# A change to a kernel

A Trainium2 kernel in raw Bass. Each change is traced through the code before it is run; then its result is given, and at the end why.

## The inputs

From the reference program:

~~~python
D_MODEL = 1024
BATCH = 1
SEQ = 256
DEPTH = 1
N_MEM = 256
D_LRU = D_MODEL // 2
LRU_BLOCKS = 8
LRU_BLOCK_DIM = D_LRU // LRU_BLOCKS
CONV_WIDTH = 4
LRU_C = 8.0
D_ATTN = D_MODEL - D_LRU
ATTN_HEADS = 8
ATTN_HEAD_DIM = D_ATTN // ATTN_HEADS
MOBA_BLOCK = 256
MOBA_TOPK = 3
MOBA_Q_CHUNK = 16
D_IN = 2 * D_LRU + 3 * D_ATTN
CROSS_HEADS = 4
CROSS_HEAD_DIM = D_MODEL // CROSS_HEADS
PEER_KEYS = 128
PEER_EXPERTS = PEER_KEYS * PEER_KEYS
PEER_HEADS = 8
PEER_TOPK = 16
PEER_QDIM = 256
PEER_HALF = PEER_QDIM // 2
PEER_TOKEN_CHUNK = 128
PEER_V_SCALE = 0.5
EPS = 1e-6
NEG = -1e30
kernel_name = "hymba_rglru_moba_peer_block"
_drawn_inputs = setup_inputs
def setup_inputs(seed: int = 0) -> dict:
    key = jax.random.key(seed)
    ks = jax.random.split(key, 32)
    def normal(k, shape, scale):
        return jax.random.normal(k, shape, jnp.float32) * scale
    def gain(k, shape):
        return 1.0 + normal(k, shape, 0.02)
    L = DEPTH
    u_a = jax.random.uniform(ks[8], (L, D_LRU), jnp.float32, minval=0.9, maxval=0.999)
    p_a = u_a ** (1.0 / LRU_C)
    lru_lambda = jnp.log(p_a) - jnp.log1p(-p_a)
    return {
        "x": normal(ks[0], (BATCH, SEQ, D_MODEL), 1.0),
        "mem": normal(ks[1], (BATCH, N_MEM, D_MODEL), 1.0),
        "ln_mix_g": gain(ks[2], (L, D_MODEL)),
        "w_in": normal(ks[3], (L, D_MODEL, D_IN), D_MODEL ** -0.5),
        "conv_w": normal(ks[4], (L, CONV_WIDTH, D_LRU), CONV_WIDTH ** -0.5),
        "conv_b": normal(ks[5], (L, D_LRU), 0.01),
        "lru_wa": normal(ks[6], (L, LRU_BLOCKS, LRU_BLOCK_DIM, LRU_BLOCK_DIM), LRU_BLOCK_DIM ** -0.5),
        "lru_ba": normal(ks[7], (L, D_LRU), 0.01),
        "lru_wx": normal(ks[9], (L, LRU_BLOCKS, LRU_BLOCK_DIM, LRU_BLOCK_DIM), LRU_BLOCK_DIM ** -0.5),
        "lru_bx": normal(ks[10], (L, D_LRU), 0.01),
        "lru_lambda": lru_lambda,
        "gn_lru_g": gain(ks[11], (L, D_LRU)),
        "gn_attn_g": gain(ks[12], (L, D_ATTN)),
        "w_out": normal(ks[13], (L, D_MODEL, D_MODEL), D_MODEL ** -0.5),
        "ln_cross_g": gain(ks[14], (L, D_MODEL)),
        "ln_mem_g": gain(ks[15], (L, D_MODEL)),
        "w_cq": normal(ks[16], (L, D_MODEL, D_MODEL), D_MODEL ** -0.5),
        "w_ck": normal(ks[17], (L, D_MODEL, D_MODEL), D_MODEL ** -0.5),
        "w_cv": normal(ks[18], (L, D_MODEL, D_MODEL), D_MODEL ** -0.5),
        "w_co": normal(ks[19], (L, D_MODEL, D_MODEL), D_MODEL ** -0.5),
        "ln_ffn_g": gain(ks[20], (L, D_MODEL)),
        "peer_wq": normal(ks[21], (L, D_MODEL, PEER_HEADS * PEER_QDIM), D_MODEL ** -0.5),
        "peer_subkeys": normal(ks[22], (L, PEER_HEADS, 2, PEER_KEYS, PEER_HALF), PEER_HALF ** -0.5),
        "peer_u": normal(ks[23], (L, PEER_EXPERTS, D_MODEL), D_MODEL ** -0.5),
        "peer_v": normal(ks[24], (L, PEER_EXPERTS, D_MODEL), PEER_V_SCALE),
        "ln_final_g": gain(ks[25], (D_MODEL,)),
    }
def setup_inputs(seed=0):
    import zlib
    import numpy as np
    out = dict(_drawn_inputs(seed))
    spreads = {}
    factors = {'lru_ba': 8.0,
     'lru_bx': 6.934,
     'gn_lru_g': 2.789,
     'ln_cross_g': 7.406,
     'ln_mem_g': 6.05,
     'ln_final_g': 7.841,
     'ln_ffn_g': 8.0}
    for name, (base, spread) in spreads.items():
        noise = np.random.default_rng([zlib.crc32(name.encode()), seed]).standard_normal(out[name].shape)
        drawn = base * np.exp(spread * noise) if base else spread * noise
        out[name] = __import__('jax').numpy.asarray(drawn.astype(out[name].dtype))
    for name, factor in factors.items():
        out[name] = (out[name] * factor).astype(out[name].dtype)
    return out
~~~

## The kernel

This version passes the check below. Parts that the changes do not touch are left out, as marked.

~~~python
from contextlib import ExitStack
import concourse.bass as bass
from concourse import mybir
F32 = mybir.dt.float32
F32R = mybir.dt.float32r
U32 = mybir.dt.uint32
ALU = mybir.AluOpType
ACT = mybir.ActivationFunctionType
X = mybir.AxisListType.X
ds = bass.ds
P = 128
T, D = 256, 1024
TT, DC = T // P, D // P
LC = 4
HEADS, DH = 8, 64
CHEADS, CDH = 4, 256
PH, TOPK, KEYS = 8, 16, 128
CONV = 4
EPS = 1e-6
NEG = -1e30
LOWEST = -3.0e38
WCOL = 256
PAR = {}
# ... lines 24 to 28 left out
NPAR = _at
UNITS = ([("w_in", WCOL * i, "cols") for i in range(8)] + [("w_in", WCOL * i, "rows") for i in range(8, 10)]
# ... lines 31 to 34 left out
U_LRU, U_GATE, U_Q, U_K, U_V, U_CK, U_CV, U_OUT, U_CQ, U_CO, U_PQ = 0, 2, 4, 6, 8, 10, 14, 18, 22, 26, 30
NU = len(UNITS)
WRAW = 4
POOL_LOW = (U_CQ, U_PQ)
DVE_EVAC = set(range(U_OUT, U_CQ)) | set(range(U_CO, U_PQ))
JPB = 8
GRP = 4
def build(nc, x, mem, par, wa, wx, w, keys_t, u_t, v, g_final, out):
    ctx = ExitStack()
    with ctx:
        base = 16512
        def at(name, off, shape, dt=F32):
            return nc.alloc_sbuf_tensor_at(name, [P] + shape, dt, offset=base + off)
        def sem(name):
            return ctx.enter_context(nc.semaphore(name))
        K = 1024
        act_w = at("act_w", 0, [KEYS, T])
        xr = at("xr", 128 * K, [TT, D])
        xt = at("xt", 136 * K, [DC, 2, T], F32R)
        raw = at("raw", 152 * K, [2, 2, D])
        hl = at("hl", 168 * K, [2, 2, D], F32R)
        hl2 = at("hl2", 128 * K, [2, D], F32R)
        hl3v = at("hl3v", 136 * K, [2, D], F32R)
        oh_i1 = at("oh_i1", 136 * K, [2, GRP, P])
        gfin = at("gfin", 146 * K, [D])
        sqd = at("sqd", 140 * K, [3, GRP, P])
        fin = at("fin", 128 * K, [TT, D])
        m = 184 * K
        ident = at("ident", m, [P]); m += 512
        iota = at("iota", m, [P]); m += 512
        pars = at("pars", m, [NPAR]); m += 288
        ones = at("ones", m, [8]); m += 32
        stat = at("stat", m, [112]); m += 448
        kt3 = at("kt3", m, [3, T]); m += 3 * K
        krow = at("krow", m, [3, TT, P]); m += 3 * K
        oh_at = m
        hl3u = at("hl3u", m, [2, D], F32R)
        oh_i0 = at("oh_i0", m, [2, GRP, P])
        oh_j0 = at("oh_j0", m + 4 * K, [2, GRP, P])
        whl = at("whl", m, [4, 2, T], F32R)
        m += 8 * K
        oh_j1 = at("oh_j1", m, [2, GRP, P])
        cand = at("cand", m, [256])
        candw = at("candw", m + K, [256])
        rwork = at("rwork", m + 2 * K, [P])
        eq = at("eq", m + 2 * K + 512, [2, TOPK, TOPK])
        topv = at("topv", m + 4 * K + 512, [3, TOPK])
        topi = at("topi", m + 4 * K + 704, [3, TOPK], U32)
        posu = at("posu", m + 4 * K + 896, [2, TOPK], U32)
        posf = at("posf", m + 4 * K + 1024, [2, TOPK])
        topf = at("topf", m + 4 * K + 1152, [2, TOPK])
        m += 5 * K + 256
        mask = at("mask", m, [3 * P]); m += 1536
        assert base + m <= 229344
        wraw = at("wraw", 0, [WRAW, DC, WCOL])
        wsp = at("wsp", 32 * K, [2, 2, DC, WCOL], F32R)
        mr = at("mr", 64 * K, [TT, D])
        v_sb = at("v_sb", 64 * K, [TT, 512])
        ya = at("ya", 68 * K, [LC, T])
        memt = at("memt", 72 * K, [DC, 2, T], F32R)
        qct = at("qct", 72 * K, [DC, T])
        keys = at("keys", 80 * K, [2 * PH, KEYS])
        xs = at("xs", 88 * K, [TT, D])
        pbuf = at("pbuf", 88 * K, [2, 512])
# ... lines 99 to 104 left out
        vc = at("vc", 120 * K, [TT, D])
        srow = at("srow", 112 * K, [TT * PH, 2, KEYS])
        cx = at("cx", oh_at, [LC, T + CONV - 1])
        lru = at("lru", 152 * K, [8, LC, T])
        cv_, r_, i_, a_, th_, gel = (lru[:, k] for k in range(6))
        qt, ktt = lru[:, 6], lru[:, 7]
        def flat(ap):
            return ap.rearrange("p a b -> p (a b)")
        bank = [ctx.enter_context(nc.psum_tensor(f"bank{i}", [P, 512], F32)) for i in range(4, 8)]
        acc = ctx.enter_context(nc.psum_tensor("acc", [P, 4, 512], F32))
        SS, RS = 0, 16
        ND = 32
        SP = 48
        QS = 96
        WARM = 104
        GS = 72
# ... lines 121 to 123 left out
        s_w0, s_w0h, s_w0l, s_warm, s_yt = (sem(n) for n in ("s_w0_first", "s_w0_first_high", "s_w0_first_low", "s_warm", "s_y_tile0"))
# ... lines 125 to 136 left out
        s_cl = sem("s_cross_low")
        s_ks, s_ke, s_rt, s_ge, s_gr, s_ktr, s_kte = (sem(n) for n in (
            "s_key_scores", "s_key_rows", "s_routed", "s_gate_exp", "s_gates", "s_key_transposed", "s_key_cols"))
        s_raw = [sem(f"s_raw{i}") for i in range(2)]
        s_uh, s_ul, s_um, s_ua = (sem(n) for n in ("s_u_high", "s_u_low", "s_u_mm", "s_u_gelu"))
        s_oi, s_gi, s_dif, s_ojd, s_oja, s_sqd, s_gm, s_gw = (sem(n) for n in (
            "s_onehot_i", "s_gated_i", "s_differences", "s_onehot_j_dve", "s_onehot_j_act", "s_sq_distance", "s_route_mm", "s_route_mul"))
        s_seed = sem("s_seed")
        s_vh, s_vl, s_Wh, s_Wl, s_vm = (sem(n) for n in ("s_v_high", "s_v_low", "s_a_high", "s_a_low", "s_v_mm"))
        s_fs, s_fv, s_fd, s_fin = (sem(n) for n in ("s_fin_squares", "s_fin_var", "s_fin_dev", "s_fin"))
        def pcol(name, c, n=1):
            o = PAR[name][0] + c
            return pars[:, o:o + n]
        def rows(ap):
            return ap.rearrange("(t p) d -> p t d", p=P)
        wd = {n: a.rearrange("(c p) n -> p c n", p=P) for n, a in w.items()}
        vd = v.rearrange("(i q j) d -> q i j d", i=KEYS, j=2)
        SCB, TRB, OUB = 0, 2, 3
        def wsplit(eng, u):
            if u in POOL_LOW:
                eng.wait_ge(s_wlp, POOL_LOW.index(u) + 1)
            else:
                eng.wait_ge(s_wl, u + 1 - sum(1 for k in POOL_LOW if k < u))
        def wevac(eng, u):
            if u in (U_CQ - 1, U_PQ - 1):
                eng.wait_ge(s_res, TT if u < U_CQ else 2 * TT)
            elif u in DVE_EVAC:
                eng.wait_ge(s_wevd, sum(1 for k in DVE_EVAC - {U_CQ - 1} if k <= u))
            else:
                eng.wait_ge(s_weva, sum(1 for k in range(u + 1) if k not in DVE_EVAC))
        def norm_count(n, t):
            return TT * n + t + 1 + (n > 1)
        def eslot(k, part, second):
            return (hl[:, 0], hl[:, 1], hl2, hl3v if second else hl3u)[k][:, part]
        def oh_i(slot):
            return (oh_i0, oh_i1)[slot // 2][:, slot % 2]
        def oh_j(slot):
            return (oh_j0, oh_j1)[slot // 2][:, slot % 2]
        block = ctx.enter_context(nc.Block())
        @block.sync
        def _(sp):
            for t in range(TT):
                sp.dma_start(xr[:, t], x[P * t:P * t + P, :]).then_inc(s_x[t], 16)
            sp.dma_start(pars[:], par).then_inc(s_par, 16)
            sp.dma_start(wraw[:, 0, 0:4], wd["w_in"][:, 0:4, 0:WCOL]).then_inc(s_w0, 16)
            sp.dma_start(wraw[:, 0, 4:8], wd["w_in"][:, 4:8, 0:WCOL]).then_inc(s_wr[0], 16)
            def unit(u):
                name, c0, _ = UNITS[u]
                if u >= WRAW:
                    wsplit(sp, u - WRAW)
                sp.dma_start(wraw[:, u % WRAW], wd[name][:, :, c0:c0 + WCOL]).then_inc(s_wr[u % WRAW], 16)
            unit(1)
            sp.dma_start(mr[:], rows(mem)).then_inc(s_mem, 16)
            for u in range(2, WRAW):
                unit(u)
            sp.wait_ge(s_const, 7)
            for k, src in enumerate((wa, wx)):
                for half in range(2):
                    q = slice(64 * half, 64 * half + 64)
# ... lines 196 to 201 left out
            for q in range(2):
                sp.dma_start(raw[:, q], u_t[q]).then_inc(s_raw[q], 16)
            with sp.Fori(1, KEYS // 4) as it:
                for q in range(2):
                    sp.wait_ge(s_ul, it * 4 - 4 + 2 * q + 2)
                    sp.dma_start(raw[:, q], u_t[ds(it * 2 + q, 1)].rearrange("o p j d -> (o p) j d")).then_inc(s_raw[q], 16)
            for q in range(2):
                sp.wait_ge(s_ul, KEYS - 4 + 2 * q + 2)
                sp.dma_start(raw[:, q], vd[q]).then_inc(s_raw[q], 16)
            sp.wait_ge(s_um, KEYS)
            sp.dma_start(gfin[:], g_final.rearrange("(o d) -> o d", o=1).broadcast_to([P, D])).then_inc(s_gf, 16)
            with sp.Fori(1, KEYS // 4) as it:
                for q in range(2):
                    sp.wait_ge(s_vl, it * 4 - 4 + 2 * q + 2)
                    sp.dma_start(raw[:, q], vd[ds(it * 2 + q, 1)].rearrange("o i j d -> (o i) j d")).then_inc(s_raw[q], 16)
            for t in range(TT):
                for n in range(2):
                    sp.wait_ge(s_fin, 2 * t + n + 1)
                    sp.dma_start(out[P * t:P * t + P, 512 * n:512 * n + 512], fin[:, t, 512 * n:512 * n + 512]).then_inc(s_out, 16)
            sp.wait_ge(s_out, 2 * 16 * TT)
        @block.gpsimd
        def _(pool):
            nc.gpsimd.memset(bd[:].rearrange("p a b c -> p (a b c)"), 0.0).then_inc(s_const, 1)
            nc.gpsimd.memset(ident[:], 0.0).then_inc(s_pool, 1)
            nc.gpsimd.memset(mask[:], 0.0).then_inc(s_pool, 1)
            pool.wait_ge(s_pool, 2)
            nc.gpsimd.affine_select(out=ident[:], in_=ident[:], compare_op=ALU.not_equal, fill=1.0, base=0,
                                    pattern=[[-1, P]], channel_multiplier=1).then_inc(s_const, 1)
            nc.gpsimd.affine_select(out=mask[:, 0:P], in_=mask[:, 0:P], compare_op=ALU.is_ge, fill=NEG, base=0,
                                    pattern=[[-1, P]], channel_multiplier=1).then_inc(s_const, 1)
            nc.gpsimd.affine_select(out=mask[:, P:3 * P], in_=mask[:, P:3 * P], compare_op=ALU.is_ge, fill=NEG, base=P,
                                    pattern=[[-1, 2 * P]], channel_multiplier=1).then_inc(s_const, 1)
            nc.gpsimd.iota(iota[:], pattern=[[1, P]], base=0, channel_multiplier=0,
                           allow_small_or_imprecise_dtypes=True).then_inc(s_const, 1)
            nc.gpsimd.memset(ones[:], 1.0).then_inc(s_const, 1)
            nc.gpsimd.memset(cx[:, :, 0:CONV - 1], 0.0).then_inc(s_const, 1)
            def add(dst, src):
                return nc.gpsimd.tensor_tensor(dst, dst, src, ALU.add)
            pool.wait_ge(s_gss, 1)
            add(r_[:, 0], r_[:, 1]).then_inc(s_gad, 1)
            add(r_[:, 2], r_[:, 3]).then_inc(s_gad, 1)
            pool.wait_ge(s_gad, 2)
            add(r_[:, 0], r_[:, 2]).then_inc(s_gad, 1)
            for c in range(1, LC):
                pool.wait_ge(s_gss, 1 + c + 1)
                pool.wait_ge(s_gad, 2 + c)
                add(i_[:, 0], i_[:, c]).then_inc(s_gad, 1)
            for u in POOL_LOW:
                pool.wait_ge(s_wh, u + 1)
                nc.gpsimd.tensor_tensor(wsp[:, u % 2, 1], wraw[:, u % WRAW], wsp[:, u % 2, 0].bitcast(F32),
                                        ALU.subtract).then_inc(s_wlp, 1)
            pool.wait_ge(s_kte, 3)
            pool.wait_ge(s_um, KEYS)
            def gate_rows(g, t0, slot):
                pool.wait_ge(s_oi, g + 1)
                nc.gpsimd.tensor_tensor(oh_i(slot), oh_i(slot), kt3[:, 2, ds(t0, GRP)].unsqueeze(2).broadcast_to([P, GRP, P]),
                                        ALU.mult).then_inc(s_gi, 1)
            def differences(t0, seen=None):
                if seen is not None:
                    pool.wait_ge(s_oja, seen)
                nc.gpsimd.tensor_tensor(sqd[:, 0], kt3[:, 1, ds(t0, GRP)].unsqueeze(2).broadcast_to([P, GRP, P]),
                                        iota[:].unsqueeze(1).broadcast_to([P, GRP, P]), ALU.subtract).then_inc(s_dif, 1)
            differences(0)
            with pool.Fori(0, T // GRP // 4 - 1) as it:
                for slot in range(4):
                    gate_rows(it * 4 + slot, it * (4 * GRP) + GRP * slot, slot)
                    if slot == 1:
                        differences(it * (4 * GRP) + 4 * GRP, it * 3 + 1)
            for slot in range(4):
                g = T // GRP - 4 + slot
                gate_rows(g, GRP * g, slot)
        @block.scalar
        def _(act):
            chain = [0]
            def link(ins):
                chain[0] += 1
                ins.then_inc(s_act, 1)
                act.wait_ge(s_act, chain[0])
            def w_high(u):
                act.wait_ge(s_wr[u % WRAW], 16 * (u // WRAW + 1))
                if u >= 2:
                    act.wait_ge(s_wmm, u - 1)
                nc.scalar.activation(wsp[:, u % 2, 0], wraw[:, u % WRAW], ACT.Copy).then_inc(s_wh, 1)
            def unit(u):
                if u + 2 < NU:
                    w_high(u + 2)
                if u in DVE_EVAC:
                    return
                act.wait_ge(s_wmm, u + 1)
                dst = unit_dst(u)
                for k in range(2):
                    last = nc.scalar.activation(dst(k), acc[:, 2 * (u % 2) + k, 0:WCOL], ACT.Copy)
                last.then_inc(s_weva, 1)
            def warm_sqrt():
                nc.scalar.activation(stat[:, WARM + 1:WARM + 2], stat[:, WARM:WARM + 1], ACT.Sqrt)
            def tile_deviation(n, t):
                act.wait_ge(s_var, norm_count(n, t))
                nc.scalar.activation(stat[:, RS + 2 * n + t:RS + 2 * n + t + 1], stat[:, SS + 2 * n + t:SS + 2 * n + t + 1],
                                     ACT.Sqrt).then_inc(s_std, 1)
            def squares(n, t, src, junk):
                nc.scalar.activation(junk[:, t], src[:, t], ACT.Square,
                                     accum_out=stat[:, SS + 2 * n + t:SS + 2 * n + t + 1]).then_inc(s_sq, 1)
            def split0(c0, c1):
                return nc.scalar.activation(wsp[:, 0, 0, c0:c1], wraw[:, 0, c0:c1], ACT.Copy)
            def t_high(k, gain, dst):
                for c in range(DC):
                    if c % 2 == 0:
                        act.wait_ge(s_tr, 4 * k + c // 2 + 1)
                    nc.scalar.activation(dst[:, c, 0], bank[c // 2][:, T * (c % 2):T * (c % 2) + T], ACT.Copy,
                                         scale=pcol(gain, c)).then_inc(s_th, 1)
            def unit_dst(u):
                def cols(dst, u0):
                    return lambda k: dst[:, 2 * (u - u0) + k]
                def token_rows(dst, u0):
                    return lambda k: dst[:, k, WCOL * (u - u0):WCOL * (u - u0) + WCOL]
# ... lines 317 to 344 left out
            for mch in range(LC):
                nc.scalar.activation(cv_[:, mch], cx[:, mch, 0:T], ACT.Identity, scale=pcol("conv_w", mch),
                                     bias=pcol("conv_b", mch)).then_inc(s_cv, 1)
            t_high(1, "ln_mem", memt)
            act.wait_ge(s_spe, 1)
            nc.scalar.activation(stat[:, SP + 4:SP + 8], stat[:, SP:SP + 4], ACT.Exp, scale=-1.0).then_inc(s_spc, 1)
            for u in (2, 3):
                unit(u)
            for mch in range(LC):
                act.wait_ge(s_lg, mch + 1)
                nc.scalar.activation(r_[:, mch], bank[mch][:, 0:T], ACT.Sigmoid, bias=pcol("ba", mch))
                nc.scalar.activation(i_[:, mch], bank[mch][:, T:2 * T], ACT.Sigmoid, bias=pcol("bx", mch)).then_inc(s_sg, 1)
            for u in (4, 5):
                unit(u)
# ... lines 359 to 368 left out
            act.wait_ge(s_b2, 1)
            nc.scalar.activation(th_[:], th_[:], ACT.Sqrt, scale=-1.0).then_inc(s_sqr, 1)
            unit(8)
            def group_high(c):
                src, gain = (a_, "gn_lru") if c < LC else (ya, "gn_attn")
                nc.scalar.activation(mixt[:, c, 0], src[:, c % LC], ACT.Copy, scale=pcol(gain, c % LC)).then_inc(s_gh, 1)
            def softmax_exp(n, scale, widths, src):
                slot = n % 2
                st = ND + 6 * slot
                act.wait_ge(s_mx, n + 1)
                o = 0
                for t, wdt in enumerate(widths):
                    last = nc.scalar.activation(pbuf[:, slot, o:o + wdt], src[:, o:o + wdt], ACT.Exp, scale=scale,
                                                bias=stat[:, st + t:st + t + 1], accum_out=stat[:, st + 2 + t:st + 3 + t])
                    o += wdt
                last.then_inc(s_ex, 1)
            def probs_t(n, cols):
                slot = n % 2
                act.wait_ge(s_pt, n + 1)
                if n >= 2:
                    act.wait_ge(s_pv, n - 1)
                nc.scalar.activation(ptr[:, slot, 0:cols], bank[TRB][:, 0:cols], ACT.Copy).then_inc(s_pe, 1)
            for h in range(HEADS):
# ... lines 392 to 394 left out
                if h == 2:
                    act.wait_ge(s_y, 1)
                    nc.scalar.activation(r_[:], a_[:], ACT.Square).then_inc(s_gss, 1)
                    for c in range(LC):
                        group_high(c)
            for c in range(LC, DC):
                act.wait_ge(s_pve, 2 * (c - LC) + 2)
                group_high(c)
                nc.scalar.activation(i_[:, c - LC], ya[:, c - LC], ACT.Square).then_inc(s_gss, 1)
            unit(U_OUT - 1)
            act.wait_ge(s_var, 5)
            nc.scalar.activation(stat[:, RS + 12:RS + 16], stat[:, SS + 12:SS + 16], ACT.Sqrt).then_inc(s_std, 1)
            def residual_units(u0, n):
                def quarter(t, q):
                    c = QS + 4 * t + q
                    return nc.scalar.activation(xs[:, t, WCOL * q:WCOL * q + WCOL], xr[:, t, WCOL * q:WCOL * q + WCOL],
                                                ACT.Square, accum_out=stat[:, c:c + 1])
# ... lines 412 to 421 left out
            def after_norm(u, k, gain):
                act.wait_ge(s_wr[(u + 2) % WRAW], 16 * ((u + 2) // WRAW + 1))
                act.wait_ge(s_wmm, u + 1)
                nc.scalar.activation(wsp[:, u % 2, 0, 0:4], wraw[:, (u + 2) % WRAW, 0:4], ACT.Copy)
                t_high(k, gain, xt)
                nc.scalar.activation(wsp[:, u % 2, 0, 4:8], wraw[:, (u + 2) % WRAW, 4:8], ACT.Copy).then_inc(s_wh, 1)
            residual_units(U_OUT, 2)
            after_norm(U_CQ - 1, 2, "ln_cross")
            def cross_exp(h):
                n = HEADS + h
                softmax_exp(n, CDH ** -0.5, (T, T), bank[SCB + n % 2])
            def cross_out(h):
                act.wait_ge(s_pv, HEADS + h + 1)
                nc.scalar.activation(oct_[:, 2 * h:2 * h + 2, 0], bank[OUB][:].rearrange("p (c t) -> p c t", c=2),
                                     ACT.Copy).then_inc(s_gh, 1)
# ... lines 437 to 457 left out
            for n in range(8):
                act.wait_ge(s_ks, n + 1)
                nc.scalar.activation(sr[:, n // 4, 512 * (n % 4):512 * (n % 4) + 512], bank[n % 4][:], ACT.Copy).then_inc(s_ke, 1)
            def split_high(k, landed, free, ready, second=False):
                if landed is not None:
                    act.wait_ge(s_raw[k // 2], landed)
                if free is not None:
                    act.wait_ge(*free)
                nc.scalar.activation(eslot(k, 0, second), raw[:, k // 2, k % 2], ACT.Copy).then_inc(ready, 1)
            def gelu(j, k):
                act.wait_ge(s_um, j + 1)
                nc.scalar.activation(act_w[:, ds(j, 1)].rearrange("p o t -> p (o t)"), bank[k % 4][:, 0:T], ACT.Gelu).then_inc(s_ua, 1)
            act.wait_ge(s_pv, HEADS + CHEADS)
            for k in range(4):
                split_high(k, 16 if k % 2 == 0 else None, (s_seed, 1) if k == 2 else None, s_uh)
            base16 = 16 * (KEYS // 4)
            with act.Fori(0, KEYS // JPB - 1) as it:
                for jj in range(JPB):
                    j = it * JPB + jj
                    if jj == JPB - 1:
                        act.wait_ge(s_rt, it + 1)
                    gelu(j, jj)
                    split_high(jj % 4, (it * 2 + (jj // 4 + 2)) * 16 if jj % 2 == 0 else None, (s_um, j + 1), s_uh)
            act.wait_ge(s_rt, TT * PH)
            nc.scalar.activation(krow[:, 2], krow[:, 2], ACT.Exp).then_inc(s_ge, 1)
            for jj in range(JPB):
                j = KEYS - JPB + jj
                if jj < 4:
                    split_high(jj, base16 if jj % 2 == 0 else None, (s_um, j + 1), s_uh)
                elif jj < 7:
                    split_high(jj - 4, base16 + 16 if jj % 2 == 0 else None, (s_um, j + 1), s_vh, second=True)
                gelu(j, jj)
                if 4 <= jj < 7:
                    nc.scalar.activation(kt3[:, jj - 4], bank[jj - 4][:, T:2 * T], ACT.Copy).then_inc(s_kte, 1)
            def onehots(it, n, g, t0, slot, first):
                if not first:
                    act.wait_ge(s_gm, g - 3)
                if slot == 0:
                    act.wait_ge(s_dif, it + 1)
                    last = nc.scalar.activation(sqd[:, 0], sqd[:, 0], ACT.Square)
                for k in range(GRP if slot else 0):
                    last = nc.scalar.activation(sqd[:, slot, k], iota[:], ACT.Square, scale=-1.0, bias=kt3[:, 1, ds(t0 + k, 1)])
                last.then_inc(s_sqd, 1)
                act.wait_ge(s_sqd, n + 1)
                nc.scalar.activation(oh_j(slot), sqd[:, slot], ACT.Relu, scale=-1.0, bias=ones[:, 0:1]).then_inc(s_oja, 1)
            act.wait_ge(s_kte, 3)
            for slot in range(3):
                onehots(0, slot, slot, GRP * slot, slot, True)
            with act.Fori(1, T // GRP // 4) as it:
                for slot in range(3):
                    onehots(it, it * 3 + slot, it * 4 + slot, it * (4 * GRP) + GRP * slot, slot, False)
            def a_high(j, slot):
                nc.scalar.activation(whl[:, slot, 0], act_w[:, ds(j, 1)].rearrange("p o t -> p (o t)"), ACT.Copy).then_inc(s_Wh, 1)
            act.wait_ge(s_gw, T // GRP)
            for k in range(4):
                a_high(k, k)
            split_high(3, None, None, s_vh, second=True)
            with act.Fori(0, KEYS // 4 - 1) as it:
                for k in range(4):
                    split_high(k, (it + 2) * 16 + base16 if k % 2 == 0 else None, (s_vm, it * 4 + (k + 1)), s_vh, second=True)
                    a_high(it * 4 + (k + 4), k)
            warm_sqrt()
            for t in range(TT):
                act.wait_ge(*((s_yt, 1) if t == 0 else (s_vm, KEYS)))
                nc.scalar.activation(xs[:, t].rearrange("p (a n) -> p a n", a=2), acc[:, 2 * t:2 * t + 2, :], ACT.Square,
                                     accum_out=stat[:, SS + t:SS + t + 1]).then_inc(s_fs, 1)
                act.wait_ge(s_fv, t + 1)
                nc.scalar.activation(stat[:, RS + t:RS + t + 1], stat[:, SS + t:SS + t + 1], ACT.Sqrt).then_inc(s_fd, 1)
        @block.vector
        def _(dve):
            V = nc.vector
            chain = [0]
            def link(ins):
                chain[0] += 1
                ins.then_inc(s_dve, 1)
                dve.wait_ge(s_dve, chain[0])
            def w_low(u):
                dve.wait_ge(s_wh, u + 1)
                V.tensor_tensor(wsp[:, u % 2, 1], wraw[:, u % WRAW], wsp[:, u % 2, 0].bitcast(F32), ALU.subtract).then_inc(s_wl, 1)
            def unit(u):
                if u + 2 < NU:
                    w_low(u + 2)
            def tile_norm(n, t, src, dst):
                dve.wait_ge(s_sq, TT * n + t + 1 if n < 2 else 2 * TT + 5 * (n - 2) + 3 + t + 1)
                ss = stat[:, SS + 2 * n + t:SS + 2 * n + t + 1]
                if n >= 2:
                    link(V.tensor_reduce(ss, stat[:, QS + 4 * t:QS + 4 * t + 4], X, ALU.add))
                V.tensor_scalar(ss, ss, 1.0 / D, EPS, ALU.mult, ALU.add).then_inc(s_var, 1)
                dve.wait_ge(s_std, norm_count(n, t))
                rd = stat[:, RS + 2 * n + t:RS + 2 * n + t + 1]
                link(V.reciprocal(rd, rd))
                V.tensor_scalar(dst[:, t], src[:, t], rd, None, ALU.mult).then_inc(s_xs, 1)
            def t_low(k, gain, dst):
                for c in range(DC):
                    dve.wait_ge(s_th, DC * k + c + 2 - c % 2)
                    V.scalar_tensor_tensor(dst[:, c, 1], bank[c // 2][:, T * (c % 2):T * (c % 2) + T], pcol(gain, c),
                                           dst[:, c, 0].bitcast(F32), ALU.mult, ALU.subtract).then_inc(s_tl, 1)
# ... lines 555 to 561 left out
            def split0(c0, c1):
                return V.tensor_tensor(wsp[:, 0, 1, c0:c1], wraw[:, 0, c0:c1], wsp[:, 0, 0, c0:c1].bitcast(F32), ALU.subtract)
# ... lines 564 to 620 left out
            def masked_max(h):
                slot = h % 2
                dve.wait_ge(s_sc, h + 1)
                if h >= 2:
                    dve.wait_ge(s_pt, h - 1)
                link(V.scalar_tensor_tensor(pbuf[:, slot, 0:3 * P], bank[SCB + slot][:, 0:3 * P], DH ** -0.5, mask[:],
                                            ALU.mult, ALU.add))
                V.tensor_reduce(stat[:, ND + 6 * slot:ND + 6 * slot + 1], pbuf[:, slot, 0:P], X, ALU.max, negate=True)
                V.tensor_reduce(stat[:, ND + 6 * slot + 1:ND + 6 * slot + 2], pbuf[:, slot, P:3 * P], X, ALU.max,
                                negate=True).then_inc(s_mx, 1)
            def head_out(h):
                half = slice(64 * (h % 2), 64 * (h % 2) + 64)
                dve.wait_ge(s_pv, h + 1)
                V.tensor_copy(ya[half, h // 2], bank[OUB][half, 0:T]).then_inc(s_pve, 1)
            masked_max(0)
            unit(8)
            def group_low(c):
                src, gain = (a_, "gn_lru") if c < LC else (ya, "gn_attn")
                dve.wait_ge(s_gh, c + 1)
                V.scalar_tensor_tensor(mixt[:, c, 1], src[:, c % LC], pcol(gain, c % LC), mixt[:, c, 0].bitcast(F32),
                                       ALU.mult, ALU.subtract).then_inc(s_gl, 1)
# ... lines 642 to 666 left out
            def out_residual(u, t):
                c0 = WCOL * (u - U_OUT)
                xc = xr[:, t, c0:c0 + WCOL]
                for g in range(2):
                    last = V.scalar_tensor_tensor(xc, acc[:, 2 * (u % 2) + t, WCOL * g:WCOL * g + WCOL],
                                                  rs[:, 2 * g + t:2 * g + t + 1], xc, ALU.mult, ALU.add)
                    if g == 0:
                        link(last)
                return last
            def cross_residual(u, t):
                c0 = WCOL * (u - U_CO)
                xc = xr[:, t, c0:c0 + WCOL]
                return V.tensor_tensor(xc, acc[:, 2 * (u % 2) + t, 0:WCOL], xc, ALU.add)
# ... lines 680 to 695 left out
            def cross_max(h):
                n = HEADS + h
                st = ND + 6 * (n % 2)
                dve.wait_ge(s_sc, n + 1)
                link(V.tensor_reduce(stat[:, st:st + 2], bank[SCB + n % 2][:].rearrange("p (t k) -> p t k", t=TT), X, ALU.max))
                dve.wait_ge(s_pt, n - 1)
                V.tensor_scalar(stat[:, st:st + 2], stat[:, st:st + 2], -CDH ** -0.5, None, ALU.mult).then_inc(s_mx, 1)
                normalise(n, (T, T))
            def cross_low(h):
                dve.wait_ge(s_gh, DC + h + 1)
                V.tensor_tensor(oct_[:, 2 * h:2 * h + 2, 1], bank[OUB][:].rearrange("p (c t) -> p c t", c=2),
                                oct_[:, 2 * h:2 * h + 2, 0].bitcast(F32), ALU.subtract).then_inc(s_cl, 1)
# ... lines 708 to 722 left out
            for u in range(U_PQ, NU):
                unit(u)
            def split_low(k, ready, have, second=False):
                dve.wait_ge(*have)
                V.tensor_tensor(eslot(k, 1, second), raw[:, k // 2, k % 2], eslot(k, 0, second).bitcast(F32),
                                ALU.subtract).then_inc(ready, 1)
            ROUTE_LINKS = 20
            chain0 = chain[0]
            def route_pass(it, part):
                n = [5 * part]
                def rlink(ins):
                    n[0] += 1
                    ins.then_inc(s_dve, 1)
                    dve.wait_ge(s_dve, it * ROUTE_LINKS + (chain0 + n[0]))
                def best16(src, work, k):
                    rlink(V.max(topv[:, k, 0:8], src))
                    rlink(V.match_replace(work, topv[:, k, 0:8], src, LOWEST))
                    rlink(V.max(topv[:, k, 8:16], work))
                    V.max_index(topi[:, k, 0:8], topv[:, k, 0:8], src)
                    rlink(V.max_index(topi[:, k, 8:16], topv[:, k, 8:16], work))
# ... lines 743 to 745 left out
                elif part == 2:
                    rlink(V.tensor_tensor(cand[:].rearrange("p (a b) -> p a b", a=TOPK),
                                          topv[:, 0].unsqueeze(2).broadcast_to([P, TOPK, TOPK]),
                                          topv[:, 1].unsqueeze(1).broadcast_to([P, TOPK, TOPK]), ALU.add))
                    best16(cand[:], candw[:], 2)
                else:
                    V.tensor_scalar(posu[:, 0], topi[:, 2], 4, None, ALU.logical_shift_right)
                    rlink(V.tensor_scalar(posu[:, 1], topi[:, 2], 15, None, ALU.bitwise_and))
                    rlink(V.tensor_copy(flat(posf[:]), flat(posu[:])))
                    rlink(V.tensor_tensor(eq[:].rearrange("p a k b -> p (a k) b"),
                                          flat(posf[:]).unsqueeze(2).broadcast_to([P, 2 * TOPK, TOPK]),
                                          iota[:, 0:TOPK].unsqueeze(1).broadcast_to([P, 2 * TOPK, TOPK]), ALU.is_equal))
                    rlink(V.tensor_tensor(eq[:], eq[:], topf[:].unsqueeze(2).broadcast_to([P, 2, TOPK, TOPK]), ALU.mult))
                    kr = krow[:].rearrange("p a t (h k) -> p a (t h) k", k=TOPK)
                    rlink(V.tensor_reduce(kr[:, 0:2, ds(it, 1)].rearrange("p a o k -> p a (o k)"), eq[:], X, ALU.add))
                    V.tensor_scalar(kr[:, 2, ds(it, 1)], topv[:, 2:3], topv[:, 2, 0:1], None, ALU.subtract).then_inc(s_rt, 1)
            for k in range(4):
                split_low(k, s_ul, (s_uh, k + 1))
            dve.wait_ge(s_ke, 8)
            parts = 0
            for j in range(KEYS - 1):
                if j < KEYS - 4:
                    split_low(j % 4, s_ul, (s_uh, j + 5))
                else:
                    split_low(j % 4, s_vl, (s_vh, j + 5 - KEYS), second=True)
                if parts < 4 * TT * PH and 5 * (j + 1) // 8 > parts:
                    route_pass(parts // 4, parts % 4)
                    parts += 1
                if j == KEYS - JPB:
                    dve.wait_ge(s_ge, 1)
                    gk = krow[:, 2].rearrange("p t (h k) -> p (t h) k", k=TOPK)
                    gs = stat[:, GS:GS + TT * PH]
                    chain[0] = chain0 + ROUTE_LINKS * TT * PH
                    link(V.tensor_reduce(gs, gk, X, ALU.add))
                    link(V.reciprocal(gs, gs))
                    V.tensor_tensor(gk, gk, gs.unsqueeze(2).broadcast_to([P, TT * PH, TOPK]), ALU.mult).then_inc(s_gr, 1)
            dve.wait_ge(s_kte, 3)
            dve.wait_ge(s_ua, KEYS)
            def equal(dst, key, t0):
                return V.tensor_tensor(dst, iota[:].unsqueeze(1).broadcast_to([P, GRP, P]),
                                       kt3[:, key, ds(t0, GRP)].unsqueeze(2).broadcast_to([P, GRP, P]), ALU.is_equal)
            def onehots(t0, slot):
                equal(oh_i(slot), 0, t0).then_inc(s_oi, 1)
                if slot == 3:
                    equal(oh_j(slot), 1, t0).then_inc(s_ojd, 1)
            def weigh(g, t0, slot):
                dve.wait_ge(s_gm, g + 1)
                aw = act_w[:, :, ds(t0, GRP)]
                V.tensor_tensor(aw, bank[slot][:].rearrange("p (t j) -> p j t", t=GRP), aw, ALU.mult).then_inc(s_gw, 1)
            for slot in range(4):
                onehots(GRP * slot, slot)
            with dve.Fori(0, T // GRP // 4 - 1) as it:
                for slot in range(4):
                    weigh(it * 4 + slot, it * (4 * GRP) + GRP * slot, slot)
                    onehots(it * (4 * GRP) + GRP * (slot + 4), slot)
            for slot in range(4):
                g = T // GRP - 4 + slot
                weigh(g, GRP * g, slot)
            def a_low(j, slot):
                dve.wait_ge(s_Wh, j + 1)
                V.tensor_tensor(whl[:, slot, 1], act_w[:, ds(j, 1)].rearrange("p o t -> p (o t)"), whl[:, slot, 0].bitcast(F32),
                                ALU.subtract).then_inc(s_Wl, 1)
            for k in range(4):
                a_low(k, k)
            split_low(3, s_vl, (s_vh, 4), second=True)
            with dve.Fori(0, KEYS // 4 - 1) as it:
                for k in range(4):
                    split_low(k, s_vl, (s_vh, it * 4 + (k + 5)), second=True)
                    a_low(it * 4 + (k + 4), k)
            dve.wait_ge(s_gf, 16)
            for t in range(TT):
                dve.wait_ge(s_fs, t + 1)
# ... lines 818 to 820 left out
                for n in range(2):
                    V.scalar_tensor_tensor(fin[:, t, 512 * n:512 * n + 512], acc[:, 2 * t + n, :], stat[:, RS + t:RS + t + 1],
                                           gfin[:, 512 * n:512 * n + 512], ALU.mult, ALU.mult).then_inc(s_fin, 1)
        @block.tensor
        def _(pe):
            def transposes(n, src):
                for t in range(TT):
                    pe.wait_ge(s_xs, TT * n + t + 1)
                    for c in range(DC):
                        o = T * (c % 2) + P * t
                        last = pe.transpose(bank[c // 2][:, o:o + P], src[:, t, P * c:P * c + P], ident[:])
                        if t == 1 and c % 2:
                            last.then_inc(s_tr, 1)
            def unit(u, xin, fresh=None, part=(0, DC)):
# ... lines 835 to 862 left out
            def scores(h):
                half = slice(64 * (h % 2), 64 * (h % 2) + 64)
                b = bank[SCB + h % 2]
                if h >= 2:
                    pe.wait_ge(s_mx, h - 1)
                pe.matmul(b[:, 0:P], qt[half, h // 2, 0:P], ktt[half, h // 2, 0:P], start=True, stop=True)
                pe.matmul(b[:, P:3 * P], qt[half, h // 2, P:2 * P], ktt[half, h // 2, :], start=True, stop=True).then_inc(s_sc, 1)
            def probs_t(h):
                pe.wait_ge(s_pn, h + 1)
                if h >= 1:
                    pe.wait_ge(s_pe, h)
                p = pbuf[:, h % 2]
                pe.transpose(bank[TRB][:, 0:P], p[:, 0:P], ident[:])
                pe.transpose(bank[TRB][:, P:2 * P], p[:, P:2 * P], ident[:])
                pe.transpose(bank[TRB][:, 2 * P:3 * P], p[:, 2 * P:3 * P], ident[:]).then_inc(s_pt, 1)
            def head_pv(h):
                half = slice(64 * (h % 2), 64 * (h % 2) + 64)
                pe.wait_ge(s_pe, h + 1)
                if h >= 1:
                    pe.wait_ge(s_pve, h)
                vh = slice(DH * h, DH * h + DH)
                pe.matmul(bank[OUB][half, 0:T], v_sb[:, 0, vh], ptr[:, h % 2, 0:T], start=True, stop=False)
                pe.matmul(bank[OUB][half, P:T], v_sb[:, 1, vh], ptr[:, h % 2, T:T + P], start=False, stop=True).then_inc(s_pv, 1)
            pe.wait_ge(s_const, 7)
            transposes(0, xs)
# ... lines 888 to 895 left out
            for mch in range(LC):
                pe.matmul(bank[mch][:, 0:T], bd[:, 0, mch], cv_[:, mch], start=True, stop=True)
                pe.matmul(bank[mch][:, T:2 * T], bd[:, 1, mch], cv_[:, mch], start=True, stop=True).then_inc(s_lg, 1)
            for u in range(4, 9):
                unit(u, xt)
# ... lines 901 to 927 left out
            def cross_scores(h):
                n = HEADS + h
                b = bank[SCB + n % 2]
                pe.wait_ge(s_ex, n - 1)
                for t in range(TT):
                    for c in range(2):
                        last = pe.matmul(b[:, T * t:T * t + T], qct[:, 2 * h + c, P * t:P * t + P], kct[:, 2 * h + c, :],
                                         start=(c == 0), stop=(c == 1))
                last.then_inc(s_sc, 1)
            def cross_probs_t(h):
                n = HEADS + h
                pe.wait_ge(s_pn, n + 1)
                pe.wait_ge(s_pe, n)
                for t in range(TT):
                    for k in range(TT):
                        last = pe.transpose(bank[TRB][:, T * k + P * t:T * k + P * t + P], pbuf[:, n % 2, T * t + P * k:T * t + P * k + P],
                                            ident[:])
                last.then_inc(s_pt, 1)
# ... lines 946 to 1002 left out
            last.then_inc(s_seed, 1)
            def u_keys(it, first=False, last_pass=False):
                for k in range(4):
                    pe.wait_ge(s_ul, it * 4 + (k + 1))
                    if first:
                        pe.wait_ge(s_ke, 5 + k)
                    else:
                        pe.wait_ge(s_ua, it * 4 + (k - 3))
                    uh = eslot(k, 0, False).rearrange("p (c i) -> p c i", c=DC)
                    ul = eslot(k, 1, False).rearrange("p (c i) -> p c i", c=DC)
                    for c in range(DC):
                        pe.matmul(bank[k][:, 0:T], uh[:, c], xt[:, c, 0], start=(c == 0), stop=False)
                        pe.matmul(bank[k][:, 0:T], uh[:, c], xt[:, c, 1], start=False, stop=False)
                        last = pe.matmul(bank[k][:, 0:T], ul[:, c], xt[:, c, 0], start=False, stop=(c == DC - 1))
                    if last_pass and k < 3:
                        if k == 0:
                            pe.wait_ge(s_gr, 1)
                        for t in range(TT):
                            last = pe.transpose(bank[k][:, T + P * t:T + P * t + P], krow[:, k, t], ident[:])
                    last.then_inc(s_um, 1)
            u_keys(0, first=True)
            with pe.Fori(1, KEYS // 4 - 1) as it:
                u_keys(it)
            u_keys(KEYS // 4 - 1, last_pass=True)
            pe.wait_ge(s_ua, KEYS)
            pe.wait_ge(s_kte, 3)
            def route(it, slot, first=False):
                pe.wait_ge(s_gi, it * 4 + (slot + 1))
                if slot == 3:
                    pe.wait_ge(s_ojd, it + 1)
                else:
                    pe.wait_ge(s_oja, it * 3 + (slot + 1))
                if not first:
                    pe.wait_ge(s_gw, it * 4 + (slot - 3))
                for k in range(GRP):
                    last = pe.matmul(bank[slot][:, P * k:P * k + P], oh_i(slot)[:, k], oh_j(slot)[:, k], start=True, stop=True)
                last.then_inc(s_gm, 1)
            for slot in range(4):
                route(0, slot, first=True)
            with pe.Fori(1, T // GRP // 4) as it:
                for slot in range(4):
                    route(it, slot)
            def v_key(j, slot, last_key=False):
                pe.wait_ge(s_vl, j + 1)
                pe.wait_ge(s_Wl, j + 1)
                vh, vl = eslot(slot, 0, True), eslot(slot, 1, True)
                for t in range(TT):
                    ah, al = whl[:, slot, 0, P * t:P * t + P], whl[:, slot, 1, P * t:P * t + P]
                    for k, (a, b) in enumerate(((ah, vh), (ah, vl), (al, vh))):
                        for n in range(2):
                            last = pe.matmul(acc[:, 2 * t + n], a, b[:, 512 * n:512 * n + 512], start=False,
                                             stop=last_key and k == 2, skip_group_check=True)
                    if last_key and t == 0:
                        last.then_inc(s_yt, 1)
                last.then_inc(s_vm, 1)
            with pe.Fori(0, KEYS // 4 - 1) as it:
                for slot in range(4):
                    v_key(it * 4 + slot, slot)
            for slot in range(4):
                v_key(KEYS - 4 + slot, slot, last_key=slot == 3)
def kernel(**inputs):
    import numpy as np
    import concourse.bacc as bacc
    from concourse.bass_utils import run_bass_kernel_spmd as run
    def chunks(a, n):
        return np.asarray(a).reshape(-1, n, P).transpose(2, 0, 1).reshape(P, -1)
    i = {k: np.asarray(a) for k, a in inputs.items()}
    par = np.concatenate([
        chunks(i["ln_mix_g"][0], DC), chunks(i["ln_mem_g"][0], DC), chunks(i["ln_cross_g"][0], DC), chunks(i["ln_ffn_g"][0], DC),
        chunks(i["gn_lru_g"][0], LC), chunks(i["gn_attn_g"][0], LC), chunks(i["conv_w"][0], LC), chunks(i["conv_b"][0], LC),
        chunks(i["lru_ba"][0], LC), chunks(i["lru_bx"][0], LC), chunks(i["lru_lambda"][0], LC)], axis=1)
    u_t = i["peer_u"][0].reshape(KEYS, KEYS // 2, 2, DC, P).transpose(1, 4, 2, 3, 0).reshape(KEYS // 2, P, 2, D)
    keys_t = i["peer_subkeys"][0].reshape(2 * PH, KEYS, P).transpose(2, 0, 1)
    arrays = {
        "x": i["x"][0], "mem": i["mem"][0], "par": par, "wa": i["lru_wa"][0], "wx": i["lru_wx"][0],
        "w_in": i["w_in"][0], "w_ck": i["w_ck"][0], "w_cv": i["w_cv"][0], "w_out": i["w_out"][0], "w_cq": i["w_cq"][0],
        "w_co": i["w_co"][0], "w_pq": i["peer_wq"][0], "keys_t": keys_t, "u_t": u_t, "v": i["peer_v"][0],
        "g_final": i["ln_final_g"],
    }
    arrays = {k: np.ascontiguousarray(a) for k, a in arrays.items()}
    nc = bacc.Bacc("TRN2", target_bir_lowering=False, num_devices=1)
    ap = {k: nc.dram_tensor(k, a.shape, mybir.dt.from_np(a.dtype), kind="ExternalInput").ap() for k, a in arrays.items()}
    out = nc.dram_tensor("out", (T, D), F32, kind="ExternalOutput").ap()
    w = {k: ap[k] for k in ("w_in", "w_ck", "w_cv", "w_out", "w_cq", "w_co", "w_pq")}
    build(nc, ap["x"], ap["mem"], ap["par"], ap["wa"], ap["wx"], w, ap["keys_t"], ap["u_t"], ap["v"], ap["g_final"], out)
    r = run(nc, [arrays], core_ids=[0])
    return r.results[0]["out"].reshape(1, T, D)
~~~

## The check

Each version is built for the chip and then run in the instruction-level simulator with its race detector on. The run must end, and the outputs must be finite and agree with the reference within bounds. A version can fail by a data race, a semaphore race, a deadlock, NaN or inf, wrong values, a read of memory that it has not written, or a refusal by the build. The simulator fills memory that was never written with NaN and refuses most reads of bytes that still belong to an earlier tile.

## Change 1, to the kernel above

~~~diff
--- before.py
+++ after.py
@@ -57,8 +57,8 @@
         hl3v = at("hl3v", 136 * K, [2, D], F32R)
         oh_i1 = at("oh_i1", 136 * K, [2, GRP, P])
         gfin = at("gfin", 146 * K, [D])
-        sqd = at("sqd", 140 * K, [3, GRP, P])
-        fin = at("fin", 128 * K, [TT, D])
+        sqd12 = at("sqd12", 140 * K, [2, GRP, P])
+        fin = at("fin", 96 * K, [TT, D])
         m = 184 * K
         ident = at("ident", m, [P]); m += 512
         iota = at("iota", m, [P]); m += 512
@@ -66,14 +66,15 @@
         ones = at("ones", m, [8]); m += 32
         stat = at("stat", m, [112]); m += 448
         kt3 = at("kt3", m, [3, T]); m += 3 * K
+        sqd0 = at("sqd0", m, [GRP, P])
         krow = at("krow", m, [3, TT, P]); m += 3 * K
         oh_at = m
         hl3u = at("hl3u", m, [2, D], F32R)
-        oh_i0 = at("oh_i0", m, [2, GRP, P])
+        oh_j1 = at("oh_j1", m, [2, GRP, P])
         oh_j0 = at("oh_j0", m + 4 * K, [2, GRP, P])
         whl = at("whl", m, [4, 2, T], F32R)
         m += 8 * K
-        oh_j1 = at("oh_j1", m, [2, GRP, P])
+        oh_i0 = at("oh_i0", m, [2, GRP, P])
         cand = at("cand", m, [256])
         candw = at("candw", m + K, [256])
         rwork = at("rwork", m + 2 * K, [P])
@@ -168,6 +169,8 @@
             return TT * n + t + 1 + (n > 1)
         def eslot(k, part, second):
             return (hl[:, 0], hl[:, 1], hl2, hl3v if second else hl3u)[k][:, part]
+        def sqd(slot):
+            return sqd12[:, slot - 1] if slot else sqd0[:]
         def oh_i(slot):
             return (oh_i0, oh_i1)[slot // 2][:, slot % 2]
         def oh_j(slot):
@@ -251,7 +254,6 @@
                 nc.gpsimd.tensor_tensor(wsp[:, u % 2, 1], wraw[:, u % WRAW], wsp[:, u % 2, 0].bitcast(F32),
                                         ALU.subtract).then_inc(s_wlp, 1)
             pool.wait_ge(s_kte, 3)
-            pool.wait_ge(s_um, KEYS)
             def gate_rows(g, t0, slot):
                 pool.wait_ge(s_oi, g + 1)
                 nc.gpsimd.tensor_tensor(oh_i(slot), oh_i(slot), kt3[:, 2, ds(t0, GRP)].unsqueeze(2).broadcast_to([P, GRP, P]),
@@ -259,7 +261,7 @@
             def differences(t0, seen=None):
                 if seen is not None:
                     pool.wait_ge(s_oja, seen)
-                nc.gpsimd.tensor_tensor(sqd[:, 0], kt3[:, 1, ds(t0, GRP)].unsqueeze(2).broadcast_to([P, GRP, P]),
+                nc.gpsimd.tensor_tensor(sqd0[:], kt3[:, 1, ds(t0, GRP)].unsqueeze(2).broadcast_to([P, GRP, P]),
                                         iota[:].unsqueeze(1).broadcast_to([P, GRP, P]), ALU.subtract).then_inc(s_dif, 1)
             differences(0)
             with pool.Fori(0, T // GRP // 4 - 1) as it:
@@ -494,12 +496,12 @@
                     act.wait_ge(s_gm, g - 3)
                 if slot == 0:
                     act.wait_ge(s_dif, it + 1)
-                    last = nc.scalar.activation(sqd[:, 0], sqd[:, 0], ACT.Square)
+                    last = nc.scalar.activation(sqd0[:], sqd0[:], ACT.Square)
                 for k in range(GRP if slot else 0):
-                    last = nc.scalar.activation(sqd[:, slot, k], iota[:], ACT.Square, scale=-1.0, bias=kt3[:, 1, ds(t0 + k, 1)])
+                    last = nc.scalar.activation(sqd(slot)[:, k], iota[:], ACT.Square, scale=-1.0, bias=kt3[:, 1, ds(t0 + k, 1)])
                 last.then_inc(s_sqd, 1)
                 act.wait_ge(s_sqd, n + 1)
-                nc.scalar.activation(oh_j(slot), sqd[:, slot], ACT.Relu, scale=-1.0, bias=ones[:, 0:1]).then_inc(s_oja, 1)
+                nc.scalar.activation(oh_j(slot), sqd(slot), ACT.Relu, scale=-1.0, bias=ones[:, 0:1]).then_inc(s_oja, 1)
             act.wait_ge(s_kte, 3)
             for slot in range(3):
                 onehots(0, slot, slot, GRP * slot, slot, True)
@@ -779,8 +781,7 @@
                     link(V.tensor_reduce(gs, gk, X, ALU.add))
                     link(V.reciprocal(gs, gs))
                     V.tensor_tensor(gk, gk, gs.unsqueeze(2).broadcast_to([P, TT * PH, TOPK]), ALU.mult).then_inc(s_gr, 1)
-            dve.wait_ge(s_kte, 3)
-            dve.wait_ge(s_ua, KEYS)
+            dve.wait_ge(s_kte, 1)
             def equal(dst, key, t0):
                 return V.tensor_tensor(dst, iota[:].unsqueeze(1).broadcast_to([P, GRP, P]),
                                        kt3[:, key, ds(t0, GRP)].unsqueeze(2).broadcast_to([P, GRP, P]), ALU.is_equal)
@@ -793,6 +794,9 @@
                 aw = act_w[:, :, ds(t0, GRP)]
                 V.tensor_tensor(aw, bank[slot][:].rearrange("p (t j) -> p j t", t=GRP), aw, ALU.mult).then_inc(s_gw, 1)
             for slot in range(4):
+                if slot == 2:
+                    dve.wait_ge(s_kte, 3)
+                    dve.wait_ge(s_um, KEYS)
                 onehots(GRP * slot, slot)
             with dve.Fori(0, T // GRP // 4 - 1) as it:
                 for slot in range(4):
@@ -1042,24 +1046,28 @@
             with pe.Fori(1, T // GRP // 4) as it:
                 for slot in range(4):
                     route(it, slot)
-            def v_key(j, slot, last_key=False):
+            def v_wait(j):
                 pe.wait_ge(s_vl, j + 1)
                 pe.wait_ge(s_Wl, j + 1)
+            def v_tile(slot, t, last_key=False):
                 vh, vl = eslot(slot, 0, True), eslot(slot, 1, True)
-                for t in range(TT):
-                    ah, al = whl[:, slot, 0, P * t:P * t + P], whl[:, slot, 1, P * t:P * t + P]
-                    for k, (a, b) in enumerate(((ah, vh), (ah, vl), (al, vh))):
-                        for n in range(2):
-                            last = pe.matmul(acc[:, 2 * t + n], a, b[:, 512 * n:512 * n + 512], start=False,
-                                             stop=last_key and k == 2, skip_group_check=True)
-                    if last_key and t == 0:
-                        last.then_inc(s_yt, 1)
-                last.then_inc(s_vm, 1)
+                ah, al = whl[:, slot, 0, P * t:P * t + P], whl[:, slot, 1, P * t:P * t + P]
+                for k, (a, b) in enumerate(((ah, vh), (ah, vl), (al, vh))):
+                    for n in range(2):
+                        last = pe.matmul(acc[:, 2 * t + n], a, b[:, 512 * n:512 * n + 512], start=False,
+                                         stop=last_key and k == 2, skip_group_check=True)
+                return last
             with pe.Fori(0, KEYS // 4 - 1) as it:
                 for slot in range(4):
-                    v_key(it * 4 + slot, slot)
+                    v_wait(it * 4 + slot)
+                    v_tile(slot, 0)
+                    v_tile(slot, 1).then_inc(s_vm, 1)
             for slot in range(4):
-                v_key(KEYS - 4 + slot, slot, last_key=slot == 3)
+                v_wait(KEYS - 4 + slot)
+                last = v_tile(slot, 0, slot == 3)
+            last.then_inc(s_yt, 1)
+            for slot in range(4):
+                v_tile(slot, 1, slot == 3).then_inc(s_vm, 1)
 def kernel(**inputs):
     import numpy as np
     import concourse.bacc as bacc
~~~

### Trace

1. Hunks in order (offsets from `base`, K = 1024).
- `sqd` splits into `sqd12` at 140K–144K and `sqd0` at the address of `krow`; `fin` moves from 128K to 96K–104K.
- With M = `oh_at`: `oh_j1` moves to M..M+4K (over `hl3u`, `whl`), `oh_i0` to M+8K..M+12K (over `cand`, `candw`, `rwork`, part of `eq`). `m` advances as before.
- Helper `sqd(slot)`.
- Pool: `wait_ge(s_um, KEYS)` removed; `differences` writes `sqd0`.
- Act: `onehots` uses `sqd0` and `sqd(slot)`.
- DVE: waits `s_kte` 3 and `s_ua` KEYS become `s_kte` 1; slot 2 gets `s_kte` 3 and `s_um` KEYS.
- PE: `v_key` splits; the last four keys run tile 0 four times, `s_yt`, then tile 1 four times.

2. Meaning of `s_um` and `s_kte`. `u_keys` increments `s_um` once per key on its last instruction. In the last pass, keys 124, 125, 126 (k = 0, 1, 2) end with transposes of `krow[:, k, t]`, giving `s_um` 125, 126, 127; key 127 (k = 3) reads `hl3u` and `xt` and gives 128. On Act, the tail has j = 120 + jj; `gelu(j, jj)` waits `s_um` j+1, and for jj = 4, 5, 6 the `kt3[:, jj - 4]` copy follows. So `s_kte` 1, 2, 3 imply `s_um` 125, 126, 127, and never 128.

3. `sqd0` over `krow`. `sqd0` is 4·128·4 = 2048 bytes; `krow[:, 0]` and `krow[:, 1]` are 1024 bytes each. Is `krow` still read when Pool's `differences(0)` writes? Pool waits `s_kte` 3, hence `s_um` 127. The transposes of `krow[:, 0]` carry increment 125 and those of `krow[:, 1]` increment 126; the Trainium skill, "TensorE: Matmul & The Clock Gate", states matmuls end in program order, so t = 0 is covered too. DVE's writes of `krow` precede `s_rt` and `s_gr`, which PE waits on at k = 0 (`pe.wait_ge(s_gr, 1)`). The removed wait protected old `sqd[:, 0]` at 140K inside `xt` (136K–152K), which Pool no longer writes. Closed by `pool.wait_ge(s_kte, 3)`.

4. `sqd12` over `xt`. `xt` chunk c takes 2K, so 140K–144K are chunks 2 and 3, read by key 127. `sqd12[:, 0]` and `[:, 1]` sit at 140K and 142K (old slots 1, 2 at 142K, 144K). Act writes them after `gelu(127, 7)`, which holds `act.wait_ge(s_um, 128)`. They are also over `hl3v` low half (140K–144K), written by DVE's `split_low(3, ..., second=True)` after the last `weigh`, which waits `s_gm` 64; `route` for those groups waited on `s_oja` up to 48, so the last Relu reading `sqd12` is done. `gfin` at 146K is clear of it. Each slot is written by Square before the Relu under the same name, joined by `s_sqd`.

5. `sqd0` cycle. Pool writes at trip `it`, slot 1, after `s_oja` it·3+1, the Relu of slot 0 in block `it`; Act waits `s_dif` it+1. Pool makes 1 + 15 = 16 increments, Act needs up to 16 at it = 15. Unchanged logic under a new name.

6. DVE slots 0 and 1 early. `onehots(0, 0)` and `onehots(4, 1)` read `kt3[:, 0]` only, written by the copy giving `s_kte` 1. They write `oh_i0`, over the routing scratch. Do earlier users remain? `cand`, `candw`, `eq` are DVE-only in the printed lines, each access followed by `rlink`; the last `route_pass` has 5(j+1)//8 > 63, j = 102, and the `link`s at j = 120 follow. Parts 0 and 1 of `route_pass` are left out. `lru`/`cx` users at `oh_at` lie in M..M+8K, not here. `topf` at M+8K+4K+1152 is beyond `oh_i0`. Pool's `gate_rows` waits `s_oi` g+1 and has `s_kte` 3 for `kt3[:, 2]`. No conflict found.

7. DVE slots 2 and 3. `oh_i(2)`, `oh_i(3)` are `oh_i1` at 136K–140K over `xt` chunks 0, 1; `oh_j(3)` is `oh_j1[:, 1]` at M+2K..M+4K over the high half of `hl3u`. Both are read by key 127, and `dve.wait_ge(s_um, KEYS)` precedes the writes. The writer of `hl3u` high, Act's `split_high(3)` at jj = 3, precedes `s_uh` 128, then `s_ul` 128, then PE's key 127. `kt3[:, 1]` is covered by `s_kte` 3. Act's `oh_j(2)` at M..M+2K and `oh_j0` at M+4K follow its own `s_um` 128 wait; the DVE write of `hl3u` low reaches it through `s_ul` and PE.

8. The dropped `s_ua` wait on DVE. `weigh` reads `act_w`, written by 128 gelus. It waits `s_gm` g+1; PE does `pe.wait_ge(s_ua, KEYS)` before the first `route`, so the order holds through PE. That same wait and `s_kte` 3 keep the `route` writes to `bank[slot]` off Act's reads.

9. Reuse of one-hot slots. DVE's `onehots` for group g+4 follows `weigh(g)` with `s_gm` g+1; Act waits `s_gm` g−3. `whl` over M..M+8K now covers `oh_j1` and `oh_j0`: `a_high` follows `act.wait_ge(s_gw, 64)`, `a_low` follows `s_Wh`; all routes have finished. No wait forms a cycle: `s_um` 128 needs `s_ul` 128 (DVE j = 123) and `s_ua` 124, both earlier.

10. PE tail. Loop it = 0..30 gives `s_vm` 124; the tail adds 4, total 128, matching Act's `(s_vm, KEYS)`. Act's slot reuse waits reach `s_vm` 30·4+4 = 124, all in the loop. Keys 124–127 occupy slots 0–3 and nothing overwrites them after. `v_wait` covers `s_vl`, `s_Wl` 125..128 during the tile 0 pass. Each bank of `acc` gets the same 3 matmuls per key, all `start=False`, with `stop` on slot 3, k = 2, per bank. After `s_yt`, Act and then DVE read `acc[:, 0:2]` while PE writes `acc[:, 2:4]`; the Trainium skill, "PSUM — Partial Sum Buffer", states different banks run clean, and each `acc` row is 512 fp32, one bank.

11. `fin` at 96K. DVE writes `fin[:, 0]` (96K–100K) after `s_fs` 1, while PE still reads `hl`, `hl2` (128K), `hl3v`, `whl`; none is at 96K, whereas the old 128K would clash with `hl2`. 96K–104K lies in `act_w` rows 96–103 (1K each). Readers: `a_high(96..103)` on Act and `a_low` on DVE, which precede `s_Wl` 104 and 128; PE waits `s_Wl` 128 before the matmul carrying `s_yt`, then Act's Square gives `s_fs`. The junk output `xs[:, t]` spans 88K–96K and ends where `fin` begins; its `act_w` rows 88–95 are ordered by the same chain. Tensors in lines 99–104 are left out. The `out` DMA waits `s_fin` after each write of `fin` under its own name.

12. Weighing. Every moved buffer has a wait chain to its last user, counts agree, space is unchanged, and no operand changes memory or engine. The riskiest new access is Pool's write of `sqd0` over `krow[:, 0:2]` without `s_um` 128; `pool.wait_ge(s_kte, 3)` closes it through `s_um` 127. Next is DVE's write over `xt` and `hl3u`, closed by `dve.wait_ge(s_um, KEYS)`. The forecast is a pass.

Verdict before the run: it passes the check (chance of passing: 85 in 100).

### Result

The version passed the check.

## Why change 1 passed

A near version read memory that it had not written, or went out of bounds:

~~~text
RuntimeError: Attempt to read data for sbuf tensor hl2_54 (id: 11) accessed memory that's potentially conflicting with
  - fin_59 (line 47, 
~~~

From that version to this one:

~~~diff
--- before.py
+++ after.py
@@ -59,5 +59,5 @@
         gfin = at("gfin", 146 * K, [D])
         sqd12 = at("sqd12", 140 * K, [2, GRP, P])
-        fin = at("fin", 128 * K, [TT, D])
+        fin = at("fin", 96 * K, [TT, D])
         m = 184 * K
         ident = at("ident", m, [P]); m += 512
~~~

The change most easily breaks at the address of `fin`. The new PE tail runs `v_tile(slot, 0, ...)` for all four slots, fires `last.then_inc(s_yt, 1)`, and only then runs `v_tile(slot, 1, ...)`, which reads every slot again. Slot 2 is `hl2` at 128K–136K. After `s_yt`, Act's Square gives `s_fs` 1 and DVE writes `fin[:, 0]`. With `fin` at `128 * K`, that 4K write lands on `hl2[:, 0]`, with no wait on tile 1's reads of it. The near version's message names this pair: a read of `hl2_54` conflicting with `fin_59`.

In the original kernel `fin` also sat at 128K, but `s_yt` fired inside `v_key` for slot 3, after all slot 2 matmuls; matmuls end in program order by the Trainium skill, "TensorE: Matmul & The Clock Gate".

`fin = at("fin", 96 * K, [TT, D])` puts it on `act_w` rows 96–103. Their last readers, `a_high` and `a_low`, precede `s_Wl` 128, which `v_wait` requires before the matmul carrying `s_yt`.

The rule comes from the code and the message: aliased bytes may be rewritten only after their last reader under the old name. On a chip the 128K placement could overwrite value rows in use, since no wait orders the write after those reads (not run).

The trace in hindsight. The forecast was right. Step 11 decided it: it saw that 128K "would clash with `hl2`" and closed 96K through `s_Wl` 128, `s_yt` and `s_fs`. One clause of step 6 is false: only `cx` sits at `oh_at`, while `lru` is at 152K–184K; neither overlaps `oh_i0`, so the step's conclusion stands. Step 12 ranked `sqd0` over `krow` as riskiest, while the near version shows the live hazard was `fin` against `hl2`. Step 6 rested on left-out parts of `route_pass`, and step 11 on left-out tensor declarations and the left-out lines before the `fin` write; the pass settles for the simulator that none of these conflicts with `oh_i0` or `fin`.

To carry over. When a loop is reordered so that a semaphore fires earlier than some reads it used to follow, list the buffers still read after the increment and compare their byte ranges with every aliased tensor that the waiting engines then write.
